# A change to a kernel

A Trainium2 kernel in Tile. Each change is traced through the code before it is run; then its result is given, and at the end why.

## The inputs

From the reference program:

~~~python
D_MODEL = 1024
BATCH = 1
SEQ = 1024
DEPTH = 2
N_MIXERS = 2
CONV_WIDTH = 3
HEAD_DIM = 64
N_Q_HEADS = D_MODEL // HEAD_DIM
N_KV_HEADS = 4
GROUP = N_Q_HEADS // N_KV_HEADS
WINDOW = 128
BLOCK = 128
D_FF = ((8 * D_MODEL // 3 + 255) // 256) * 256
QKV_WIDTH = (N_Q_HEADS + 2 * N_KV_HEADS) * HEAD_DIM
N_CONV_LAYERS = (DEPTH + 1) // 2
N_ATTN_LAYERS = DEPTH // 2
EPS = 1e-6
kernel_name = "hybrid_shortconv_swa_sink_alibi_swiglu"
_drawn_inputs = setup_inputs
def setup_inputs(seed: int = 0) -> dict:
    key = jax.random.key(seed)
    ks = jax.random.split(key, 14)
    f32 = jnp.float32
    d = D_MODEL
    def w(k, shape, fan_in):
        return jax.random.normal(k, shape, f32) * (fan_in ** -0.5)
    return {
        "x": jax.random.normal(ks[0], (BATCH, SEQ, d), f32),
        "conv_w_in": w(ks[1], (N_CONV_LAYERS, d, 3 * d), d),
        "conv_w": w(ks[2], (N_CONV_LAYERS, CONV_WIDTH, d), CONV_WIDTH),
        "conv_w_out": w(ks[3], (N_CONV_LAYERS, d, d), d),
        "attn_w_qkv": w(ks[4], (N_ATTN_LAYERS, d, QKV_WIDTH), d),
        "attn_q_gain": 1.0 + 0.05 * jax.random.normal(ks[5], (N_ATTN_LAYERS, HEAD_DIM), f32),
        "attn_k_gain": 1.0 + 0.05 * jax.random.normal(ks[6], (N_ATTN_LAYERS, HEAD_DIM), f32),
        "attn_sinks": 0.5 * jax.random.normal(ks[7], (N_ATTN_LAYERS, N_Q_HEADS), f32),
        "attn_w_o": w(ks[8], (N_ATTN_LAYERS, N_Q_HEADS * HEAD_DIM, d), N_Q_HEADS * HEAD_DIM),
        "norm_mixer": 1.0 + 0.05 * jax.random.normal(ks[9], (DEPTH, d), f32),
        "norm_ffn": 1.0 + 0.05 * jax.random.normal(ks[10], (DEPTH, d), f32),
        "ffn_w_gate_up": w(ks[11], (DEPTH, d, 2 * D_FF), d),
        "ffn_w_down": w(ks[12], (DEPTH, D_FF, d), D_FF),
    }
def setup_inputs(seed=0):
    import zlib
    import numpy as np
    out = dict(_drawn_inputs(seed))
    spreads = {}
    factors = {'attn_q_gain': 6.288, 'attn_k_gain': 6.275, 'attn_sinks': 200.0}
    for name, (base, spread) in spreads.items():
        noise = np.random.default_rng([zlib.crc32(name.encode()), seed]).standard_normal(out[name].shape)
        drawn = base * np.exp(spread * noise) if base else spread * noise
        out[name] = __import__('jax').numpy.asarray(drawn.astype(out[name].dtype))
    for name, factor in factors.items():
        out[name] = (out[name] * factor).astype(out[name].dtype)
    return out
~~~

## The kernel

This version passes the check below. Parts that the changes do not touch are left out, as marked.

~~~python
import heapq
from collections import deque
from contextlib import ExitStack
from types import SimpleNamespace
import concourse.bass as bass
import concourse.tile as tile
from concourse import mybir
from concourse._compat import with_exitstack
F32 = mybir.dt.float32
F32R = mybir.dt.float32r
AF = mybir.ActivationFunctionType
ALU = mybir.AluOpType
P = 128
D = 1024
T = 1024
NK = D // P
NB = T // P
HD = 64
NH = 16
DFF = 2816
NF = DFF // P
# ... lines 22 to 38 left out
C_ROOM = 368
WARM = 8
KINDS = 7
SUMS = {2: 3, 3: 0, 5: 2, 6: 1}
GROUP = 4
HALF = T // 2
RING = 8
PAIRS = NF // 2
# ... lines 47 to 52 stand in the diff
    sb = ctx.enter_context(tc.tile_pool(name="sb", bufs=1))
    pm = ctx.enter_context(tc.tile_pool(name="pm", bufs=1, space=bass.MemoryType.PSUM))
    dve, act, pool, pe = nc.vector, nc.scalar, nc.gpsimd, nc.tensor
    uid = [0]
    acc_tags = deque(f"acc{i}" for i in range(4))
    def slot(tag, shape=(P, D), dtype=F32, bufs=1):
        uid[0] += 1
        return sb.tile(list(shape), dtype, tag=tag, name=f"{tag}_{uid[0]}", bufs=bufs)
    def pair_slot(tag):
        return slot(tag, (P, 2, D), F32R)
# ... lines 63 to 82 left out
    def plain(ap):
        return ap.bitcast(F32)
# ... lines 85 to 114 left out
    def load_w(src, n, hi_eng=act, lo_eng=dve):
# ... lines 116 to 137 left out
    def product(ps, w, operands, n=None):
# ... lines 139 to 161 left out
    def run(gen):
        for _ in gen:
            pass
    def times(out_t, ps, in1):
        for src, c in ps.parts:
            dve.tensor_tensor(out_t[:, c], src, in1[:, c], ALU.mult)
    cst = slot("cst", (P, C_ROOM))
# ... lines 169 to 173 left out
        slot(tag, bufs=2)
# ... lines 175 to 178 left out
    X = [slot(f"X{k}") for k in range(NK)]
# ... lines 180 to 183 left out
    state = {}
    def finish_x(stage, m, first, hi_eng=act, ss_eng=pool, parts=1):
# ... lines 186 to 204 left out
            ss_eng.tensor_tensor(state["ss"], state["ss"], sq, ALU.add)
# ... lines 206 to 208 left out
        act.activation(y, t, AF.Exp, scale=-0.5)
# ... lines 210 to 224 left out
        ss = state["ss", h]
# ... lines 226 to 238 left out
        def hi():
            v["x"] = parts()
            act.copy(v["x"][:, 0], ss())
# ... lines 242 to 258 left out
        for src, c in ps.parts:
# ... lines 260 to 268 left out
    def conv_layer():
# ... lines 270 to 279 left out
        def load_x(k, c=slice(0, D)):
            nc.sync.dma_start(X[k][:, c], xT[k * P : (k + 1) * P, c])
# ... lines 282 to 285 left out
        for _ in range(WARM):
# ... lines 287 to 314 left out
        line = Line()
        at = line.at
        line.end = -2 * 18 * MM
# ... lines 318 to 320 left out
        rows = [None, None]
# ... lines 322 to 338 left out
        tools = scheme(line, ["G0", "G3", "G6", "G7", "G1", "G2", "G4", "G5"])
        units, bank_at, ring_granule = tools.units, tools.bank_at, tools.ring_granule
        B, put = operands_of(
            line,
            {
                0: ("A0", "A1"),
                1: ("A2", "A3"),
                2: ("XS2", "XS3"),
# ... lines 347 to 352 left out
        unit = 12 * MM
        halves = (lo_half, hi_half)
        plan_ = [("bx", 1), ("bx", 2), ("bx", 3), ("cc", 2), ("bx", 4), ("bx", 5), ("cc", 4), ("bx", 6), ("bx", 7), ("cc", 6)]
        n_units = len(plan_)
# ... lines 357 to 383 left out
        def part(p, odd, h):
            return lambda: X[2 * p + odd][:, halves[h]]
        def t2(p):
            def get():
                if p // 2 not in T2:
                    T2[p // 2] = slot("WL", (P, 2, HALF), bufs=2)
                return T2[p // 2][:, p % 2]
# ... lines 391 to 419 left out
        for _ in range(3 * NK):
            line.work(2, next, c1)
        keep("c1", ps_c1, "G9", line.end + 0.05)
        Y = {}
# ... lines 424 to 441 left out
        def unit_product(u, k, tag, direct):
# ... lines 443 to 446 left out
            ops_of = lambda: B[k]
            w1, w2 = sources(u)
            if not direct:
                src = {0: w1[:, 0], 1: w1[:, 1], 4: w2[:, 1]}
                src = src[k] if k in src else in_sums[u][SUMS[k]]
                ring_granule(4, ops_of, 0, get, start, True, src=src)
            else:
                raw_of = {
                    0: lambda: units[u, "w1"][:, 0],
# ... lines 456 to 463 stand in the diff
            def add(x):
                dve.tensor_tensor(x(), get(), x(), ALU.add)
            s3 = lambda: units[u, "s3"]
            flat = lambda: units[u, "sa"]
            def c22():
                dve.tensor_tensor(s3(), units[u, "b"], s3(), ALU.add)
            if k == 0:
                def f():
# ... lines 472 to 477 stand in the diff
                    at(t + 0.8, gate, j, 0, lambda: sa(0))
            if k == 2:
                if direct:
                    at(t + 0.05, lambda: act.copy(sa(1), get()))
# ... lines 482 to 484 left out
                def f():
                    units[u, "s3"] = slot(f"s{u % 2}", (P, HALF))
                    act.copy(s3(), get())
# ... lines 488 to 496 left out
                def f():
                    if u in (2, 3):
                        units[u, "s3"] = X[2 * u - 2 - 2 * (u == 2)][:, lo_half]
                    else:
                        units[u, "s3"] = slot(f"s{u % 2}", (P, HALF))
                    act.copy(s3(), get())
# ... lines 503 to 513 left out
            if k == 4:
# ... lines 515 to 521 left out
                else:
                    c3 = lambda: X[6][:, lo_half]
                    at(t + 0.05, lambda: act.copy(c3(), get()))
                    for h in (0, 1):
                        at(t + 9.5, gate, j, h, lambda h=h: sa(h))
                        at(t + 12.5, gate, j + 1, h, (c3, s3)[h])
        for k in (0, 1, 6, 5, 2, 3, 4):
# ... lines 529 to 534 stand in the diff
            def load1():
                units[u, "w1"] = slot("WR", (P, 2, 4 * P), bufs=2)
                nc.sync.dma_start(units[u, "w1"], srcs[0])
            def load2():
                units[u, "w2"] = slot("WH", (P, 2, 4 * P), bufs=2)
                nc.sync.dma_start(units[u, "w2"], srcs[1])
            def first():
                a, b = (slot("WL", (P, 2, 4 * P), bufs=2) for _ in range(2))
                units[u, "s", 2], units[u, "s", 3], units[u, "s", 5], units[u, "s", 6] = a[:, 0], a[:, 1], b[:, 0], b[:, 1]
                w1, w2 = units[u, "w1"], units[u, "w2"]
# ... lines 545 to 555 left out
        steady = lambda u, k: unit_product(u, k, {1: "P1", 5: "P0", 6: "P0"}.get(k, "acc"), True)
# ... lines 557 to 585 left out
        taps(0, 0, lambda: R["b0"], t + 53.0)
        taps(0, 1, lambda: R["b0"], t + 55.5)
        back("c1", "G11", t + 48.0)
# ... lines 589 to 651 stand in the diff
    lo_half, hi_half = slice(0, HALF), slice(HALF, T)
    class Line:
        def __init__(self):
# ... lines 655 to 658 left out
        def at(self, t, f, *args):
            self.n += 1
            heapq.heappush(self.heap, (t, self.n, f, args))
# ... lines 662 to 664 left out
        def until(self, t):
            while self.heap and self.heap[0][0] <= t + 1e-6:
                _, _, f, args = heapq.heappop(self.heap)
                f(*args)
        def run(self):
            for t, f, args in self.parts:
# ... lines 671 to 681 stand in the diff
        c = slice(j0 * P, (j0 + n) * P)
        it = {}
        def load():
            raw = slot(raw_tag, (P, 2, 2, 2 * P), bufs=2 if raw_tag == "WL" else 1)[:, :, :, 0 : n * P]
            nc.sync.dma_start(raw[:, 0], w1[:, :, c])
            nc.sync.dma_start(raw[:, 1], w2[:, :, c])
            it["raw"] = raw
# ... lines 689 to 699 stand in the diff
        if line is None:
            load()
# ... lines 702 to 706 left out
            line.at(t + (9.5 if sum_tag else 7.5), store)
    def load_pair(it, tag, w1, w2):
# ... lines 709 to 727 stand in the diff
        )
    def scheme(line, ring_tags):
        at = line.at
        units = {}
        def rooms(tags):
            out_ = []
            for tag in tags:
                if tag in ("WH", "WL"):
                    out_.append(lambda tag=tag: (slot(tag, (P, 2, 4 * P), F32R, bufs=2), tag))
                    continue
                kept = {}
                def one(i, tag=tag, kept=kept):
                    if not kept:
                        kept[0] = slot(tag, (P, 2, 2, 4 * P), F32R)
# ... lines 742 to 748 stand in the diff
        raws = {"n": 0}
        def load_raw(it, src, n):
            raw = slot(("WR", "WH")[raws["n"] % 2], (P, 4 * P), bufs=2)[:, 0 : n * P]
            raws["n"] += 1
            nc.sync.dma_start(raw, src)
            it["raw"] = raw
        def split_granule(it, raw_of, n, room, t, lo_eng=dve, lo_src=None):
            if lo_src is not None:
                split_by_transfer(it, raw_of, n, room, t, lo_src)
                return
            def hi():
                w, it["tag"] = room()
                it["w"] = w
                raw = raw_of()
                it["steps"] = split_steps(w[:, 0, 0 : n * P], w[:, 1, 0 : n * P], raw, lo_eng)
                it["steps"][0]()
            at(t, hi)
            at(t + 0.8, lambda: it["steps"][1]())
        def split_by_transfer(it, raw_of, n, room, t, lo_src):
            def hi():
                it["w"], it["tag"] = room()
                act.copy(it["w"][:, 0, 0 : n * P], raw_of())
# ... lines 771 to 778 left out
        def granule_work(it, n, ops_of, j, bank_of, start, stop, ends=()):
# ... lines 780 to 799 left out
        def ring_granule(n, ops_of, j, bank_of, start, stop, src=None, raw_of=None, room=None, split=True, lo_eng=dve, ends=(), lo_src=None):
            it = {}
            t = line.end
            if src is not None:
                at(t - LEAD - 7.0, load_raw, it, src, n)
                raw_of = lambda: it["raw"]
            if split:
                split_granule(it, raw_of, n, room or ring_room, t - LEAD, lo_eng, lo_src)
            granule_work(it, n, ops_of, j, bank_of, start, stop, ends)
            if split and room is None:
                at(line.end, lambda: ring.append(it["tag"]))
            return it
        def bank_at(u, name, tag):
            def get():
                if (u, name) not in units:
                    units[u, name] = bank(tag)
                return units[u, name]
            return get
        return SimpleNamespace(
            units=units,
            rooms=rooms,
            ring=ring,
            ring_room=ring_room,
            load_raw=load_raw,
            split_granule=split_granule,
            granule_work=granule_work,
            ring_granule=ring_granule,
            bank_at=bank_at,
# ... lines 828 to 850 stand in the diff
        def tail_weights(h, m, t):
            it = {}
            def load():
                it["w"] = Weights()
                it["w"].load(src_of(m), 0, n_op)
            def hi():
                c = slice(0, n_op * P)
                it["w"].alloc()
                it["steps"] = split_steps(it["w"].hi[:, c], it["w"].lo[:, c], it["w"].raw[:, c])
                it["steps"][0]()
# ... lines 861 to 889 left out
        def tail_item(h, m, k0=0):
# ... lines 891 to 895 left out
            def square():
                if layer and h == 0 and m == 0:
                    units["sq"] = slot("A2", (P, 3, HALF))
                if m == 0:
                    state["ss", h] = units["sq"][:, 2] if layer and h == 0 else slot(f"s{h}", (P, HALF))
                    act.activation(state["ss", h], X[m][:, c], AF.Square)
                else:
                    if layer and h == 0:
                        units["sq", h, m] = units["sq"][:, m % 2]
                    else:
                        units["sq", h, m] = slot(f"G{10 + m % 2}", (P, HALF))
                    act.activation(units["sq", h, m], X[m][:, c], AF.Square)
# ... lines 908 to 911 left out
                at(t + (4.3 if later else 1.6), lambda: dve.tensor_tensor(state["ss", h], state["ss", h], units["sq", h, m], ALU.add))
        B, put = operands_of(line, slots)
        def half_chain(h, t):
            def rows():
                units["rows", h] = bank("P2")
                return units["rows", h]
            steps = rms_rows(
# ... lines 919 to 921 left out
                rows,
                lambda: slot("G11", (P, HALF)),
            )
            for d, f in zip((2.3, 2.9, 3.7, 3.75, 5.9), steps):
                at(t + d, f)
# ... lines 927 to 981 stand in the diff
        def t_lo(p):
            return X[2 * p][:, lo_half], X[2 * p][:, hi_half], X[2 * p + 1][:, lo_half], X[2 * p + 1][:, hi_half]
        def sum_t1(p):
            b11, b12, b21, b22 = t_lo(p)
            dve.tensor_tensor(b11, b12, b11, ALU.subtract)
        def sum_t2(p):
            if p % 2 == 0:
                T2[p // 2] = slot("WL", (P, 2, HALF), bufs=2)
            b11, b12, b21, b22 = t_lo(p)
# ... lines 991 to 997 stand in the diff
        for p in range(4):
            at(t, scale, 1, 2 * p)
            at(t + 0.6, scale, 1, 2 * p + 1)
# ... lines 1001 to 1009 left out
        for p in range(4):
            put(5, p, lambda p=p: X[2 * p][:, lo_half], t - 0.8)
            t += 0.9
        for p in range(4):
            at(t, sum_t4, p)
# ... lines 1015 to 1029 stand in the diff
                if (k, u) in early:
                    it = early[k, u]
                    granule_work(it, 4, ops_of, 0, get, start, True)
                    if k < 2:
# ... lines 1034 to 1040 stand in the diff
                    1: lambda: units[u, "w1"][:, 1],
                    4: lambda: units[u, "w2"][:, 1],
                }
                ring_granule(4, ops_of, 0, get, start, True, raw_of=raw_of.get(k) or (lambda: units[u, "s", k]))
            t = line.end
# ... lines 1046 to 1058 stand in the diff
            def c22():
                dve.tensor_tensor(units[u, "s3"], units[u, "b"], units[u, "s3"], ALU.add)
            if k == 3:
                def f():
                    tag = f"s{u % 2}" if u not in (2, 3) else "X0" if u == 2 else "X2"
                    units[u, "s3"] = slot(tag, (P, HALF))
                    act.copy(units[u, "s3"], get())
# ... lines 1066 to 1071 left out
                def f():
                    H[u] = slot(("X4", "X6", "X1", "X3")[u % 4])
                    dve.tensor_tensor(H[u][:, lo_half], get(), sa(0), ALU.mult)
# ... lines 1075 to 1078 left out
            if k == 6:
                at(t + 0.05, lambda: dve.tensor_tensor(sa(1), get(), sa(1), ALU.add))
                at(t + 0.8, lambda: silu(sa(1)))
                at(t + 1.6, lambda: dve.tensor_tensor(H[u][:, hi_half], units[u, "s3"], sa(1), ALU.mult))
                if u % 2:
                    dst = hidden[layer][u // 4]
                    q = u // 2 % 2
                    tt = {}
                    def f():
                        tt["a"], tt["b"] = slot("X5", (P, 2, HALF)), slot("X7", (P, 2, HALF))
                        he = H[u - 1]
# ... lines 1090 to 1096 stand in the diff
                        nc.gpsimd.dma_start(dst[2:4, q].rearrange("k p c -> p k c"), tt["a"])
                        nc.gpsimd.dma_start(dst[4:6, q].rearrange("k p c -> p k c"), tt["b"])
                    at(t + 5.6, f)
                    at(t + 9.2, g)
                    at(t + 11.0, stores)
        def bank_tag(u, k):
            if k == 1:
                return ("P0", "P1", "P3", "P0")[u]
            return "acc" if k in (0, 2, 3, 4) or u > 1 else f"P{u}"
# ... lines 1106 to 1108 left out
        def unit_weights(u, t):
            it = {}
            def load1():
                units[u, "w1"] = slot("WR", (P, 2, 4 * P), bufs=2)
                nc.sync.dma_start(units[u, "w1"], w_gu[layer, u])
            def load2():
                units[u, "w2"] = slot("WH", (P, 2, 4 * P), bufs=2)
                nc.sync.dma_start(units[u, "w2"], w_gu[layer, NF + u])
            def first():
# ... lines 1118 to 1124 stand in the diff
                at(t - 9.3 * unit, load2)
            else:
                at(t - 11.7 * unit, load1)
                at(t - 9.4 * unit, load2)
            at(t - 6.0 * unit, first)
# ... lines 1130 to 1133 left out
        def next_operand(m, h, t):
            c = slice(h * HALF, h * HALF + HALF)
            def hi():
                g = cst[:, C_GAIN + next_stage * NK + m : C_GAIN + next_stage * NK + m + 1]
                if m not in xs:
                    xs[m] = pair_slot(f"XS{m}")
                act.activation(xs[m][:, 0, c], X[m][:, c], AF.Copy, scale=g)
# ... lines 1141 to 1145 left out
        def down_product(u, k, granules):
            m1, m2 = 2 * u, 2 * u + 1
            srcs = {0: w_dn[layer, m1][:, 0], 1: w_dn[layer, m1][:, 1], 4: w_dn[layer, m2][:, 1]}
            src = srcs[k] if k in srcs else down_sums[layer][u][SUMS[k]]
# ... lines 1150 to 1153 left out
            for g in granules:
# ... lines 1155 to 1157 left out
                ring_granule(n, lambda: HB[k], 4 * g, get, k in (0, 1, 5) and g == 0, last, src=src[:, c], ends=ends_ if last and cut else ())
            if not last:
                return
            t = line.end
# ... lines 1162 to 1175 stand in the diff
                at(t + 0.9, lambda: nc.sync.dma_start(xmid[m][:, c], X[m][:, c]))
            if next_stage is None:
                at(t + 0.8, lambda: nc.sync.dma_start(out[m * P : (m + 1) * P, c], X[m][:, c]))
                return
            first = (k, u) in ((1, 0), (5, 0))
            def square():
                sq = slot(f"s{h}", (P, HALF)) if first else slot("WL", (P, HALF), bufs=2)
                act.activation(sq, X[m][:, c], AF.Square)
                if first:
                    state["ss", h] = sq
                else:
                    units["sq", k, u] = sq
            at(t + 0.8, square)
            if not first:
                at(t + 1.6, lambda: dve.tensor_tensor(state["ss", h], state["ss", h], units["sq", k, u], ALU.add))
            if k == 6:
                next_operand(m, h, t + 0.85)
        steady = lambda u, k: unit_product(u, k, {1: "P1", 5: "P0", 6: "P0"}.get(k, "acc"), True)
# ... lines 1194 to 1229 left out
        for i, (m, j, n) in enumerate(pieces):
            weight_sums(
                down_sums[layer][m], w_dn[layer, 2 * m], w_dn[layer, 2 * m + 1], j, n, "X0", "X2" if layer else None, line,
                steady_begins + 12.0 + step * i,
            )
        if layer == 0:
            for i in range(2 * NK):
                split_ahead(i // 2, i % 2, steady_begins + 16.0 + 1.5 * step * i)
        order = ((0, 1, 2), (5, 3, 4), (6, 0, 1), (2, 4, 5), (3, 6, 0), (1, 2, 4), (5, 3, 6))
        slots2 = [[tag for k in ks for tag in slots[k]] for ks in order]
        down = 3 * PAIRS * MM
        staging = deque(["G10", "G11"])
        at(begin - 5 * unit, staging.append, "G8")
        at(begin + 8.5, staging.append, "G9")
        def load_hidden(k, i, t, t_split):
            n = min(2, PAIRS - 2 * i)
            it = {}
            def load():
                it["tag"] = staging.popleft()
                it["raw"] = slot(it["tag"], (P, 2, HALF))[:, 0:n]
# ... lines 1250 to 1256 stand in the diff
                staging.append(it["tag"])
            at(t, load)
            at(t_split, hi)
            at(t_split + 1.2, lo)
        for i, d in enumerate((7.6, 7.0, 4.7, 4.2, 3.2, 1.6)):
# ... lines 1262 to 1266 left out
        def load_x(m):
            X[m] = slot(f"X{m}")
            nc.sync.dma_start(X[m], xres[m])
# ... lines 1270 to 1288 left out
        return SimpleNamespace(xs=xs, ring=ring, begin=begin)
    def attention_layer(line, mixer):
        at = line.at
# ... lines 1292 to 1316 left out
        raw = {}
# ... lines 1318 to 1342 left out
            def hi():
                it["s"] = f(k)
                it["s"][0]()
# ... lines 1346 to 1355 left out
        room = {}
# ... lines 1357 to 1372 left out
            def get():
                if key not in d:
                    d[key] = bank(tag)
                return d[key]
# ... lines 1377 to 1397 left out
        KV = {}
# ... lines 1399 to 1429 left out
            dve.tensor_reduce(KV[b]["ss"], KV[b]["sq"], mybir.AxisListType.X, ALU.add)
# ... lines 1431 to 1488 left out
            dve.tensor_reduce(QC[m]["ss"], QC[m]["x"], mybir.AxisListType.X, ALU.add)
# ... lines 1490 to 1633 left out
        def o_lo(n, part=range(QUAD)):
            for i in part:
                pool.tensor_tensor(o_at(n, i, 1), o_room(n)[:, i * P : (i + 1) * P], plain(o_at(n, i, 0)), ALU.subtract)
        def lead_in(tail_part, tail_item):
# ... lines 1638 to 1813 left out
            def load_again(m):
                X[m] = slot(f"X{m}")
                nc.sync.dma_start(X[m], xmid[m])
# ... lines 1817 to 1825 left out
        channel_mixer(
            1,
            None,
# ... lines 1829 to 1835 stand in the diff
                ("A0", "A1"),
                ("A3", "A4"),
                ("XS0", "XS1"),
                ("XS2", "XS3"),
                ("XS6", "XS7"),
# ... lines 1841 to 1848 left out
def _tiles(w):
    import numpy as np
    k, m = w.shape[0] // P, w.shape[1] // P
    return np.ascontiguousarray(w.reshape(k, P, m, P).transpose(2, 1, 0, 3))
def _pair_tiles(w):
    import numpy as np
    k, m = w.shape[0] // P, w.shape[1] // P
    t = w.reshape(k // 2, 2, P, m, P).transpose(3, 2, 1, 0, 4)
    return np.ascontiguousarray(t).reshape(m, P, 2, k // 2 * P)
# ... lines 1858 to 1881 left out
def _layout(inp):
    import numpy as np
    qkv = inp["attn_w_qkv"][0].reshape(NK, P, -1).transpose(1, 0, 2)
    o_rows = np.arange(NH * HD).reshape(2, 2, QUAD, HD).transpose(0, 2, 1, 3).reshape(-1)
    return {
        "xT": np.ascontiguousarray(inp["x"][0].T),
# ... lines 1888 to 1894 stand in the diff
        "w_gu": np.stack([_pair_tiles(w) for w in inp["ffn_w_gate_up"]]),
        "w_dn": np.stack([_pair_tiles(w) for w in inp["ffn_w_down"]]),
    }
_NAMES = ["xT", "small", "table", "w_in", "w_out", "w_kv", "w_q", "w_o", "w_gu", "w_dn"]
def kernel(**inputs):
# ... lines 1900 to 1904 left out
    args = [
        nc.dram_tensor(f"in_{n}", arrays[n].shape, mybir.dt.from_np(arrays[n].dtype), kind="ExternalInput").ap()
        for n in _NAMES
    ]
    args.append(nc.dram_tensor("out_0", (D, T), F32, kind="ExternalOutput").ap())
# ... lines 1910 to 1913 left out
~~~

## The check

Each version is built for the chip and then run in the instruction-level simulator with its race detector on. The run must end, and the outputs must be finite and agree with the reference within bounds. A version can fail by a data race, a semaphore race, a deadlock, NaN or inf, wrong values, a read of memory that it has not written, or a refusal by the build. The simulator fills memory that was never written with NaN and refuses most reads of bytes that still belong to an earlier tile. Tile gives a tile its slot at its first write; tiles of one tag take their slots in the order in which the code first writes them, while other ready work may be reordered; a deadlock over slots is found when the kernel is built.

## Change 1, to the kernel above

~~~diff
--- before.py
+++ after.py
@@ -47,6 +47,8 @@
 SLOTS = (PAIRS + 1) // 2
 MM = 0.2265
 LEAD = 13.0
+OUT_LOWS = [(k, u) for k in range(KINDS) for u in range(GROUP)]
+FFN_LOWS = [(k, u) for k in range(KINDS) for u in range(GROUP)]
 @with_exitstack
 def trunk_kernel(ctx: ExitStack, tc: tile.TileContext, xT, small, table, w_in, w_out, w_kv, w_q, w_o, w_gu, w_dn, out):
     nc = tc.nc
@@ -456,8 +458,7 @@
                     1: lambda: units[u, "w1"][:, 1],
                     4: lambda: units[u, "w2"][:, 1],
                 }
-                lo_src = {0: w1[:, 0], 1: w1[:, 1], 4: w2[:, 1]}.get(k) if u > GROUP else None
-                ring_granule(4, ops_of, 0, get, start, True, raw_of=raw_of.get(k) or (lambda: units[u, "s", k]), lo_src=lo_src)
+                ring_granule(4, ops_of, 0, get, start, True, raw_of=raw_of.get(k) or (lambda: units[u, "s", k]))
             t = line.end
             def sa(i):
                 return units[u, "sa"][:, halves[i]]
@@ -472,6 +473,10 @@
                     units[u, "sa"] = slot(sa_tags[u])
                     act.copy(sa(0), get())
                 at(t + 0.05, f)
+            if direct and k in (0, 2) and u < n_units - 1:
+                at(t + 0.7, lambda: transfer_behind(ffn_transfers, sa((0, 0, 1)[k])))
+            if not direct and k in (5, 3):
+                at(t + 0.8, lambda: transfer_behind(out_transfers, s3()))
             if k == 1:
                 at(t + 0.05, add, lambda: sa(0))
                 if kind == "cc" and direct:
@@ -529,6 +534,12 @@
             for u in range(GROUP):
                 unit_product(u, k, "acc" if k in (0, 2, 3, 4) else f"P{u % 2}", False)
         group_end = line.end
+        ffn_transfers = deque(sums_by_transfer(first_sums[0], w_gu[0, 0:GROUP], w_gu[0, NF : NF + GROUP]))
+        out_transfers = deque(sums_by_transfer(out_sums, w_out[0:NK:2], w_out[1:NK:2]))
+        def transfer_behind(transfers, src):
+            if transfers:
+                pool.tensor_copy(cst[:, C_ROOM - 1 :], src[:, 0:1])
+                transfers.popleft()()
         def unit_weights(u, t):
             it = {}
             srcs = sources(u)
@@ -589,63 +600,125 @@
         at(t + 58.5, gate_back, 1, "c1")
         back("c0", "G10", t + 60.0)
         at(t + 70.5, gate_back, 0, "c0")
-        z = [None] * NK
-        def split_z(j, tag, h, t):
-            it = {}
-            def hi():
-                if z[j] is None:
-                    z[j] = pair_slot(tag)
-                it["steps"] = split_steps(z[j][:, 0, halves[h]], z[j][:, 1, halves[h]], Y[j][:, halves[h]])
-                it["steps"][0]()
-            at(t, hi)
-            at(t + 0.7, lambda: it["steps"][1]())
-        def load_again(m, t):
+        XR = {}
+        def load_again(i, t):
             def load():
-                X[m] = slot(f"X{m}")
-                load_x(m)
+                both = slot(f"A{2 + i}", (P, 2, D))
+                for e in (0, 1):
+                    m = 2 * i + e
+                    XR[m] = both[:, e]
+                    nc.sync.dma_start(XR[m], xT[m * P : (m + 1) * P])
             at(t, load)
-        def lead_in(part, item):
-            u = n_units - 1
+        def second_product():
+            u9 = n_units - 1
             s = line.end
+            Z, put_z = operands_of(
+                line,
+                {
+                    0: ("A0", "A1"),
+                    1: ("XS2", "XS3"),
+                    2: ("XS4", "XS5"),
+                    3: ("XS6", "XS7"),
+                    4: ("XS0", "XS1"),
+                    5: ("A0", "A1"),
+                    6: ("XS2", "XS3"),
+                },
+            )
+            T2z = {}
+            def y(p, odd, h):
+                return lambda: Y[2 * p + odd][:, halves[h]]
+            def t2z(p):
+                def get():
+                    if p // 2 not in T2z:
+                        T2z[p // 2] = slot("WL", (P, 2, HALF), bufs=2)
+                    return T2z[p // 2][:, p % 2]
+                return get
+            for p in range(4):
+                t = s + (-8.0, -6.5, -5.0, 1.5)[p]
+                put_z(0, p, y(p, 0, 0), t, sign=-1)
+                put_z(1, p, y(p, 1, 0), s + (4.0, 5.5, 7.0, 15.8)[p])
+                t = s + (9.0, 11.0, 13.0, 22.0)[p]
+                at(t, t_sum, y(p, 0, 0), y(p, 0, 1), y(p, 0, 0))
+                at(t + 0.7, t_sum, t2z(p), y(p, 1, 1), y(p, 0, 0))
+                put_z(2, p, t2z(p), t + 1.4)
+                t = s + (25.5, 28.0, 30.5, 33.0)[p]
+                at(t, t_sum, y(p, 0, 1), y(p, 0, 1), y(p, 1, 1))
+                put_z(3, p, y(p, 0, 1), t + 0.7)
+                t = s + (36.0, 38.5, 41.0, 43.5)[p]
+                at(t, t_sum, y(p, 1, 0), y(p, 1, 0), t2z(p))
+                put_z(4, p, y(p, 1, 0), t + 0.7)
+                put_z(5, p, y(p, 0, 0), s + 46.5 + 2.0 * p)
+                put_z(6, p, y(p, 1, 1), s + 55.0 + 2.0 * p, sign=-1)
+            for i in range(4):
+                load_again(i, s + (1.0, 2.0, 6.5, 7.5)[i])
+            def out_product(k, u):
+                m1, m2 = 2 * u, 2 * u + 1
+                srcs = {0: w_out[m1][:, 0], 1: w_out[m1][:, 1], 4: w_out[m2][:, 1]}
+                src = srcs[k] if k in srcs else out_sums[u][SUMS[k]]
+                name = ("w", {1: "d1", 5: "e", 6: "e"}.get(k, "d"))
+                tag = "acc"
+                if k == 1:
+                    tag = ("P1", "P2", "P3", "P1")[u]
+                if k == 5 and u < 2:
+                    tag = f"P{u}"
+                get = bank_at(u, name, tag)
+                ring_granule(4, lambda: Z[k], 0, get, k in (0, 1, 5), True, src=src, lo_src=src if (k, u) in OUT_LOWS else None)
+                t = line.end
+                m, h = {0: (m1, 0), 1: (m1, 0), 2: (m1, 1), 3: (m2, 1), 4: (m2, 0), 5: (m2, 1), 6: (m1, 1)}[k]
+                c = halves[h]
+                op = ALU.subtract if k in (0, 2, 6) else ALU.add
+                at(t + 0.05, lambda: dve.tensor_tensor(XR[m][:, c], XR[m][:, c], get(), op))
+                if k in (0, 2, 3):
+                    return
+                first = (k, u) in ((1, 0), (5, 0))
+                sq = {}
+                def square():
+                    if first:
+                        state["ss", h] = sq["x"] = slot(f"s{h}", (P, HALF))
+                    else:
+                        sq["x"] = slot(f"G{10 + u % 2}", (P, HALF))
+                    act.activation(sq["x"], XR[m][:, c], AF.Square)
+                at(t + 0.8, square)
+                at(t + 0.9, lambda: nc.gpsimd.dma_start(xres[m][:, c], XR[m][:, c]))
+                if not first:
+                    at(t + 1.6, lambda: dve.tensor_tensor(state["ss", h], state["ss", h], sq["x"], ALU.add))
             for k in (2, 5, 3):
-                steady(u, k)
-            part(0, 0, range(4))
-            steady(u, 4)
-            part(0, 1, range(4))
-            steady(u, 6)
-            tags = ("A0", "A1", "A2", "A3", "A4", "A5", "XS4", "XS5")
-            e = line.end - s
-            low = (-6.5, -5.5, 0.2, 1.2, 5.6, 6.6, 8.6, e - 2 * unit + 0.8)
-            high = (-1.5, 8.0, 10.0, e - 1.0, e + 4.0, e + 9.0, e + 14.0, e + 19.0)
-            again = (1.0, 10.0, 12.0, e + 3.5, e + 7.0, e + 12.0, e + 17.0, e + 22.0)
-            for j in range(NK):
-                split_z(j, tags[j], 0, s + low[j])
-                split_z(j, tags[j], 1, s + high[j])
-                load_again(j, s + again[j])
-            return {(0, 0): 4, (0, 1): 4}
+                steady(u9, k)
+            out_product(0, 0)
+            steady(u9, 4)
+            out_product(0, 1)
+            steady(u9, 6)
+            for u in (2, 3):
+                out_product(0, u)
+            for k in range(1, KINDS):
+                for u in range(GROUP):
+                    out_product(k, u)
+                if k == 4:
+                    begin1 = line.end
+            return begin1, line.end
         mixer = channel_mixer(
             0,
             2,
-            lambda m: w_out[m],
-            z,
-            raw_tags=("XS0", "XS1", "XS2", "XS3"),
-            extra_tags=("XS6", "XS7"),
+            None,
+            None,
+            raw_tags=None,
             line=line,
-            lead_in=lead_in,
+            front=SimpleNamespace(ring=tools.ring, x=XR, run=second_product),
             slots=(
+                ("XS6", "XS7"),
                 ("XS0", "XS1"),
+                ("A0", "A1"),
                 ("XS2", "XS3"),
+                ("A2", "A3"),
                 ("XS4", "XS5"),
-                ("A0", "A1"),
-                ("XS6", "XS7"),
-                ("A2", "A3"),
                 ("A4", "A5"),
             ),
         )
         return line, mixer
     xres = [tc.dram_tile((P, T), F32, name=f"xres{m}") for m in range(NK)]
     xmid = [tc.dram_tile((P, T), F32, name=f"xmid{m}") for m in range(NK)]
-    first_sums = [[tc.dram_tile((4, P, 4 * P), F32, name=f"s1_{l}_{u}") for u in range(GROUP)] for l in range(2)]
+    first_sums = [tc.dram_tile((GROUP, 4, P, 4 * P), F32, name=f"s1_{l}") for l in range(2)]
+    out_sums = tc.dram_tile((GROUP, 4, P, 4 * P), F32, name="s3")
     down_sums = [[tc.dram_tile((4, P, PAIRS * P), F32, name=f"s2_{l}_{u}") for u in range(GROUP)] for l in range(2)]
     wo_parts = [tc.dram_tile((2, P, NK * P), F32, name=f"wo{m}") for m in range(NK)]
     hidden = [[tc.dram_tile((KINDS, 2, P, HALF), F32, name=f"h_{l}_{i}") for i in range(SLOTS)] for l in range(2)]
@@ -671,11 +744,11 @@
                 self.until(t)
                 f(*args)
             self.until(1e9)
-    def sums_of(a11, a12, a21, a22, s2, s3, s1, s4):
+    def sums_of(a11, a12, a21, a22, s2, s3, s1, s4, op=ALU.subtract):
         return [
-            lambda: dve.tensor_tensor(s3, a11, a21, ALU.subtract),
-            lambda: dve.tensor_tensor(s2, a22, s3, ALU.subtract),
-            lambda: dve.tensor_tensor(s4, a12, s2, ALU.subtract),
+            lambda: dve.tensor_tensor(s3, a11, a21, op),
+            lambda: dve.tensor_tensor(s2, a22, s3, op),
+            lambda: dve.tensor_tensor(s4, a12, s2, op),
             lambda: dve.tensor_tensor(s1, a21, a22, ALU.add),
         ]
     def weight_sums(dst, w1, w2, j0, n, raw_tag, sum_tag, line=None, t=0.0):
@@ -689,11 +762,11 @@
         def add():
             raw = it["raw"]
             if sum_tag is None:
-                sums_in_place(it, 0, 4)
+                sums_in_place(it, 0, 4, ALU.add)
                 it["s"] = raw.rearrange("p w e c -> p (w e) c")
                 return
             s = it["s"] = slot(sum_tag, (P, 4, 2 * P), bufs=2 if sum_tag == "WL" else 1)[:, :, 0 : n * P]
-            for f in sums_of(raw[:, 0, 0], raw[:, 0, 1], raw[:, 1, 0], raw[:, 1, 1], s[:, 3], s[:, 0], s[:, 2], s[:, 1]):
+            for f in sums_of(raw[:, 0, 0], raw[:, 0, 1], raw[:, 1, 0], raw[:, 1, 1], s[:, 3], s[:, 0], s[:, 2], s[:, 1], ALU.add):
                 f()
         def store():
             nc.gpsimd.dma_start(dst[:, :, c].rearrange("s p c -> p s c"), it["s"])
@@ -709,19 +782,34 @@
         it["raw"] = slot(tag, (P, 2, 2, 4 * P))
         for i, w in enumerate((w1, w2)):
             nc.sync.dma_start(it["raw"][:, i], w)
-    def sums_in_place(it, i=0, n=2):
+    def sums_in_place(it, i=0, n=2, op=ALU.subtract):
         raw = it["raw"]
         a11, a12, a21, a22 = raw[:, 0, 0], raw[:, 0, 1], raw[:, 1, 0], raw[:, 1, 1]
         for o, a, b, op in (
-            (a11, a11, a21, ALU.subtract),
+            (a11, a11, a21, op),
             (a21, a21, a22, ALU.add),
-            (a22, a22, a11, ALU.subtract),
-            (a12, a12, a22, ALU.subtract),
+            (a22, a22, a11, op),
+            (a12, a12, a22, op),
         )[i : i + n]:
             dve.tensor_tensor(o, a, b, op)
     def store_sums(it, dst):
         nc.gpsimd.dma_start(dst.rearrange("s p c -> p s c"), it["raw"].rearrange("p w e c -> p (w e) c"))
-    def split_steps(out_hi, out_lo, raw, lo_eng=dve):
+    def sums_by_transfer(dst, w1, w2):
+        rows = lambda ap: ap.rearrange("u p c -> p u c")
+        s3, s4, s1, s2 = (rows(dst[:, i]) for i in range(4))
+        a11, a12, a21, a22 = (rows(w[:, :, e]) for w in (w1, w2) for e in (0, 1))
+        plan = [(s3, a11), (s1, a21), (s2, a22), (s4, a12), (s3, a21), (s1, a22), (s2, s3), (s4, s2)]
+        steps = []
+        for i, (to, of) in enumerate(plan):
+            how = {"accum_op": ALU.add} if i > 3 else {}
+            steps.append(lambda to=to, of=of, how=how: nc.gpsimd.dma_start(to, of, **how))
+        return steps
+    def split_steps(out_hi, out_lo, raw, lo_eng=dve, sign=1):
+        if sign < 0:
+            return (
+                lambda: act.activation(out_hi, raw, AF.Copy, scale=-1.0),
+                lambda: lo_eng.scalar_tensor_tensor(out_lo, raw, -1.0, plain(out_hi), ALU.mult, ALU.subtract),
+            )
         return (
             lambda: act.copy(out_hi, raw),
             lambda: lo_eng.tensor_tensor(out_lo, raw, plain(out_hi), ALU.subtract),
@@ -742,7 +830,7 @@
                     return kept[0][:, i], tag
                 out_ += [lambda i=i, one=one: one(i) for i in (0, 1)]
             return out_
-        ring = deque(ring_tags)
+        ring = ring_tags if isinstance(ring_tags, deque) else deque(ring_tags)
         def ring_room():
             tag = ring.popleft()
             return slot(tag, (P, 2, 4 * P), F32R), tag
@@ -828,23 +916,23 @@
         )
     def operands_of(line, slots):
         B = {k: [] for k in range(KINDS)}
-        def put(k, p, src, t, lo_eng=dve):
+        def put(k, p, src, t, lo_eng=dve, sign=1):
             it = {}
             def hi():
                 if not B[k]:
                     B[k] = [slot(tag, (P, 2, 2, HALF), F32R) for tag in slots[k]]
                 o = B[k][p // 2][:, p % 2]
-                it["steps"] = split_steps(o[:, 0, :], o[:, 1, :], src(), lo_eng)
+                it["steps"] = split_steps(o[:, 0, :], o[:, 1, :], src(), lo_eng, sign)
                 it["steps"][0]()
             line.at(t, hi)
             line.at(t + 0.9, lambda: it["steps"][1]())
         return B, put
-    def channel_mixer(layer, next_stage, src_of, operands, raw_tags, extra_tags, slots, line, lead_in):
+    def channel_mixer(layer, next_stage, src_of, operands, raw_tags, slots, line, lead_in=None, front=None):
         at = line.at
         n_op = NK
         tail = n_op * 3 * MM
         unit = 12 * MM
-        tools = scheme(line, [f"G{(3 + i) % RING}" for i in range(RING)])
+        tools = scheme(line, front.ring if front else [f"G{(3 + i) % RING}" for i in range(RING)])
         units, rooms, ring, ring_room = tools.units, tools.rooms, tools.ring, tools.ring_room
         load_raw, split_granule, granule_work = tools.load_raw, tools.split_granule, tools.granule_work
         ring_granule, bank_at = tools.ring_granule, tools.bank_at
@@ -927,55 +1015,43 @@
         def scale(h, m):
             c = slice(h * HALF, h * HALF + HALF)
             g = half_gain(layer, m)
-            dve.scalar_tensor_tensor(X[m][:, c], X[m][:, c], g, units["rows", h], ALU.mult, ALU.mult)
-        first_items = lead_in(tail_part, tail_item)
-        begin1 = line.end
-        for m in range(NK):
-            n = first_items.get((0, m), 0)
-            begin1 += (n_op - n) * 3 * MM if n < n_op else 0.0
-        origin = begin1 - 8 * tail
-        begin2 = begin1 + 8 * tail
-        for h in (0, 1):
+            x = front.x[m] if front else X[m]
+            if front and h == 0:
+                X[m] = slot(f"X{m}")
+            dve.scalar_tensor_tensor(X[m][:, c], x[:, c], g, units["rows", h], ALU.mult, ALU.mult)
+        if front:
+            begin1, begin2 = front.run()
+        else:
+            first_items = lead_in(tail_part, tail_item)
+            begin1 = line.end
             for m in range(NK):
-                if first_items.get((h, m), 0) < n_op:
-                    tail_item(h, m, first_items.get((h, m), 0))
-        whole = len(raw_tags) == GROUP
-        early = {(k, u): {} for k in range(3 if whole else 2) for u in range(GROUP)}
-        extra_rooms = rooms(extra_tags) if whole else None
+                n = first_items.get((0, m), 0)
+                begin1 += (n_op - n) * 3 * MM if n < n_op else 0.0
+            begin2 = begin1 + 8 * tail
+            for h in (0, 1):
+                for m in range(NK):
+                    if first_items.get((h, m), 0) < n_op:
+                        tail_item(h, m, first_items.get((h, m), 0))
+        early = {} if front else {(k, u): {} for k in range(2) for u in range(GROUP)}
         pairs = [{} for u in range(GROUP)]
         def first_raw(u, k):
-            if k < 2:
-                return pairs[u]["raw"][:, 0, k]
-            return pairs[u]["raw"][:, 1, 1]
+            return pairs[u]["raw"][:, 0, k]
         def load_first(u):
             if u % 2 == 0:
                 pairs[u]["both"] = slot(raw_tags[u // 2], (P, 2, 2, 4 * P))
             pairs[u]["raw"] = pairs[u - u % 2]["both"][:, u % 2 : u % 2 + 1]
             nc.sync.dma_start(pairs[u]["raw"][:, 0], w_gu[layer, u])
-        for u in range(GROUP):
-            if whole:
-                t = (origin + 4.0, origin + 12.0, begin1 + 1.0, begin1 + 8.0)[u]
-                at(t, load_pair, pairs[u], raw_tags[u], w_gu[layer, u], w_gu[layer, NF + u])
-                d = (0.0, 0.0, 3.0, 4.0)[u]
-                ts = (t + 8.0, t + 10.0, t + 18.0 + 1.5 * d)
-                at(t + 12.0 + d, sums_in_place, pairs[u], 0)
-                at(t + 14.0 + 1.5 * d, sums_in_place, pairs[u], 2)
-                at(t + 15.5 + 1.5 * d, store_sums, pairs[u], first_sums[layer][u])
-            else:
-                at(begin1 + (1.0, 2.0, 6.5, 7.5)[u], load_first, u)
-                ts = [begin1 + 8 * tail * f for f in (0.28 + 0.14 * u, 0.35 + 0.14 * u)]
-            for k in range(len(ts)):
-                split_granule(early[k, u], lambda u=u, k=k: first_raw(u, k), 4, extra_rooms[u] if k == 2 else ring_room, ts[k])
+        for u in range(0 if front else GROUP):
+            at(begin1 + (1.0, 2.0, 6.5, 7.5)[u], load_first, u)
+            for k in (0, 1):
+                split_granule(early[k, u], lambda u=u, k=k: first_raw(u, k), 4, ring_room, begin1 + 8 * tail * (0.28 + 0.14 * u + 0.07 * k))
         half_chain(0, begin1)
-        pace = (1.2, 1.8)[whole]
         t = begin1 + 7.6
         for odd in (0, 1):
-            if odd and whole:
-                pace, t = 1.2, begin1 + 31.0
             for p in range(4):
                 at(t, scale, 0, 2 * p + odd)
-                put(odd, p, lambda p=p, odd=odd: X[2 * p + odd][:, lo_half], t + 0.8)
-                t += 2 * pace
+                put(odd, p, lambda p=p, odd=odd: X[2 * p + odd][:, lo_half], t + 0.8, sign=(-1, 1)[odd])
+                t += 2.4
         half_chain(1, begin2)
         t = begin2 + 7.0
         T2 = {}
@@ -991,7 +1067,7 @@
             dve.tensor_tensor(T2[p // 2][:, p % 2], b22, b11, ALU.subtract)
         def sum_t3(p):
             b11, b12, b21, b22 = t_lo(p)
-            dve.tensor_tensor(b12, b22, b12, ALU.subtract)
+            dve.tensor_tensor(b12, b12, b22, ALU.subtract)
         def sum_t4(p):
             b11, b12, b21, b22 = t_lo(p)
             dve.tensor_tensor(b21, b21, T2[p // 2][:, p % 2], ALU.subtract)
@@ -1015,15 +1091,16 @@
             put(4, p, lambda p=p: X[2 * p + 1][:, lo_half], t + 0.6)
             t += 2.0
         for p in range(4):
-            put(6, p, lambda p=p: X[2 * p + 1][:, hi_half], t - 0.8)
+            put(6, p, lambda p=p: X[2 * p + 1][:, hi_half], t - 0.8, sign=-1)
             t += 1.0
         H = {}
-        def silu(x):
-            state["silu"] = act.activation(x, x, AF.Silu)
+        def silu(x, of=None, sign=-1.0):
+            state["silu"] = act.activation(x, x if of is None else of, AF.Silu, scale=sign)
         def unit_product(u, k, tag, direct):
             name = {0: "a", 1: "b1", 2: "a", 3: "a", 4: "a", 5: "b", 6: "b"}[k]
             get = bank_at(u, name, tag)
-            start = k in (0, 1, 5)
+            seeded = u not in (GROUP - 1, GROUP)
+            start = k in (0, 5) or k == 1 and not seeded
             ops_of = lambda: B[k]
             if u < GROUP:
                 srcs = {0: w_gu[layer, u][:, 0], 1: w_gu[layer, u][:, 1], 4: w_gu[layer, NF + u][:, 1]}
@@ -1034,7 +1111,7 @@
                         at(line.end, lambda: ring.append(it["tag"]))
                 else:
                     src = srcs[k] if k in srcs else first_sums[layer][u][SUMS[k]]
-                    ring_granule(4, ops_of, 0, get, start, True, src=src)
+                    ring_granule(4, ops_of, 0, get, start, True, src=src, lo_src=src if front and (k, u) in FFN_LOWS else None)
             else:
                 raw_of = {
                     0: lambda: units[u, "w1"][:, 0],
@@ -1046,13 +1123,24 @@
             e = {}
             def sa(i):
                 return units[u, "sa"][:, i]
+            def room():
+                units[u, "sa"] = slot(f"G{8 + u % 4}", (P, 2, HALF))
             if k == 0:
                 def f():
-                    units[u, "sa"] = slot(f"G{8 + u % 4}", (P, 2, HALF))
+                    if seeded:
+                        to = bank_at(u, "b1", bank_tag(u, 1) if u < GROUP else "P1")()
+                        act.activation(to, get(), AF.Copy, scale=-1.0)
+                        return
+                    room()
                     act.copy(sa(0), get())
                 at(t + 0.05, f)
-            if k == 1:
-                at(t + 0.05, lambda: dve.tensor_tensor(sa(0), get(), sa(0), ALU.add))
+            if k == 1 and seeded:
+                def f():
+                    room()
+                    silu(sa(0), get(), 1.0)
+                at(t + 0.05, f)
+            elif k == 1:
+                at(t + 0.05, lambda: dve.tensor_tensor(sa(0), sa(0), get(), ALU.subtract))
                 at(t + (unit + 0.7 if direct else 0.8), lambda: silu(sa(0)))
             if k == 2:
                 at(t + 0.05, lambda: act.copy(sa(1), get()))
@@ -1090,7 +1178,7 @@
                         dve.tensor_tensor(tt["b"][:, 1], he[:, hi_half], he[:, lo_half], ALU.subtract)
                         dve.tensor_tensor(tt["a"][:, 0], H[u][:, hi_half], tt["b"][:, 1], ALU.subtract)
                     def g():
-                        dve.tensor_tensor(tt["a"][:, 1], H[u][:, hi_half], H[u - 1][:, hi_half], ALU.subtract)
+                        dve.tensor_tensor(tt["a"][:, 1], H[u - 1][:, hi_half], H[u][:, hi_half], ALU.subtract)
                         dve.tensor_tensor(tt["b"][:, 0], H[u][:, lo_half], tt["a"][:, 0], ALU.subtract)
                     def stores():
                         nc.gpsimd.dma_start(dst[6, q], H[u][:, hi_half])
@@ -1118,7 +1206,7 @@
                 a, b = (slot("WL", (P, 2, 4 * P), bufs=2) for _ in range(2))
                 units[u, "s", 2], units[u, "s", 3], units[u, "s", 5], units[u, "s", 6] = a[:, 0], a[:, 1], b[:, 0], b[:, 1]
                 w1, w2 = units[u, "w1"], units[u, "w2"]
-                it["f"] = sums_of(w1[:, 0], w1[:, 1], w2[:, 0], w2[:, 1], a[:, 0], a[:, 1], b[:, 0], b[:, 1])
+                it["f"] = sums_of(w1[:, 0], w1[:, 1], w2[:, 0], w2[:, 1], a[:, 0], a[:, 1], b[:, 0], b[:, 1], ALU.add)
                 it["f"][0]()
             if u == GROUP:
                 at(t - 9.7 * unit, load1)
@@ -1162,14 +1250,15 @@
             m, h = {0: (m1, 0), 1: (m1, 0), 2: (m1, 1), 3: (m2, 1), 4: (m2, 0), 5: (m2, 1), 6: (m1, 1)}[k]
             c = slice(h * HALF, h * HALF + HALF)
             if cut:
-                at(t - 0.1, lambda: dve.tensor_tensor(X[m][:, c], get(), X[m][:, c], ALU.add))
+                at(t - 0.1, lambda: dve.tensor_tensor(X[m][:, c], X[m][:, c], get(), ALU.subtract))
                 for i, queue in enumerate((nc.sync, nc.scalar)):
                     f = slice(c.start + i * HALF // 2, c.start + (i + 1) * HALF // 2)
                     part = lambda i=i: ends_[i]()[:, 0 : HALF // 2]
-                    at(t + 0.05, lambda f=f, part=part: dve.tensor_tensor(X[m][:, f], part(), X[m][:, f], ALU.add))
+                    at(t + 0.05, lambda f=f, part=part: dve.tensor_tensor(X[m][:, f], X[m][:, f], part(), ALU.subtract))
                     at(t + 0.05, lambda f=f, queue=queue: queue.dma_start(out[m * P : (m + 1) * P, f], X[m][:, f]))
                 return
-            at(t + 0.05, lambda: dve.tensor_tensor(X[m][:, c], get(), X[m][:, c], ALU.add))
+            op = ALU.subtract if k in (0, 2, 6) else ALU.add
+            at(t + 0.05, lambda: dve.tensor_tensor(X[m][:, c], X[m][:, c], get(), op))
             if k in (0, 2, 3):
                 return
             if next_stage is not None:
@@ -1250,7 +1339,7 @@
                 nc.sync.dma_start(it["raw"], hidden[layer][i][k, 0:n].rearrange("j p c -> p j c"))
             def hi():
                 o = HB[k][i] = slot(slots2[k][i], (P, 2, 2, HALF), F32R)
-                it["steps"] = split_steps(o[:, 0:n, 0, :], o[:, 0:n, 1, :], it["raw"])
+                it["steps"] = split_steps(o[:, 0:n, 0, :], o[:, 0:n, 1, :], it["raw"], sign=-1 if k in (0, 6) else 1)
                 it["steps"][0]()
             def lo():
                 it["steps"][1]()
@@ -1829,7 +1918,6 @@
             lambda m: w_o[m],
             xs,
             raw_tags=("A5", "A2"),
-            extra_tags=None,
             line=line,
             lead_in=lead_in,
             slots=(
@@ -1888,7 +1976,7 @@
         "small": _small(inp),
         "table": _table(),
         "w_in": _pair_tiles(inp["conv_w_in"][0]),
-        "w_out": _tiles(inp["conv_w_out"][0]),
+        "w_out": _pair_tiles(inp["conv_w_out"][0]),
         "w_kv": np.ascontiguousarray(qkv[:, :, NH * HD :]),
         "w_q": np.ascontiguousarray(qkv[:, :, : NH * HD]),
         "w_o": _tiles(inp["attn_w_o"][0][o_rows]),
~~~

### Trace

1. Hunks in order.
 - `OUT_LOWS` and `FFN_LOWS`: 28 (k, u) pairs each.
 - Conv `unit_product`: `lo_src` dropped. `transfer_behind` added after k 0 and 2 (direct) and 5 and 3 (group). It writes the last column of `cst`.
 - `ffn_transfers` and `out_transfers`: eight gpsimd DMAs each over DRAM tiles.
 - `lead_in` and `split_z` become `second_product`. Tags A0..A5, XS0..XS7, WL, G10/G11, s0/s1; banks acc, P0..P3.
 - `first_sums` becomes one tile per layer; `out_sums` is new.
 - `sums_of` and `sums_in_place` take an `op` (default subtract); `weight_sums` and the mixer's `unit_weights` pass ADD. `sums_by_transfer` is new; `split_steps` and `put` get `sign`.
 - `channel_mixer`: `front`, T3 reversed, seeded b1 bank, silu scale, down-product signs.
 - `w_out` moves to `_pair_tiles`.

2. Is the algebra with added weights right? New sums: s3=a11+a21, s2=a22+s3, s4=a12+s2, s1=a21+a22. That is the old scheme with row 1 of A negated. Then M1=-a11·b11, M6=s2·T2, M7=-s3·T3, M5=s1·T1, M3=-s4·b22. Operand 0 has sign -1 and gives M1. Operand 6 has sign -1 and gives M3. T3 becomes b12-b22 and gives M7. Operand 1 keeps its sign, so it gives a12·b21. The row-1 outputs come out negated, and `op = ALU.subtract if k in (0, 2, 6)` takes them off: k=0 removes M1, k=1 adds a12·b21, k=2 removes M1+M6, k=6 removes M5+M3. Row 2: k=3 adds M1+M6+M7, k=5 adds M5, k=4 adds the C21 sum, since T4 is stored as b21-T2. Consistent.

3. Does the FFN form follow? Unseeded: `sa(0) - get()` = M1 - a12·b21 = -gate, and silu uses scale -1. k=6 yields -gate for the hi half, scale -1 as well. Seeded: the bank gets -M1, k=1 adds a12·b21, silu scale is 1.0. In the hidden store, `H[u - 1]` hi minus `H[u]` hi is b12-b22 in `tt["a"][:, 1]`, stored as k=3. `load_hidden` negates k 0 and 6. The cut end is a subtract. All agree.

4. Indices of the transfers: dst 0..3 = s3, s4, s1, s2; `SUMS` has 2→3, 3→0, 5→2, 6→1. Plan: s3=a11, s1=a21, s2=a22, s4=a12, then s3+=a21, s1+=a22, s2+=s3, s4+=s2. The last two read finished sums. `rows` gives (128, 4, 512) on both sides. In-place order in `sums_in_place`: a11=s3, a21=s1, a22=s2, a12=s4; the tuple is built before the loop rebinds `op`. Correct.

5. Can an accumulate land before the copy it adds to? The Trainium skill's DMA page says DMAs on one queue are not ordered and that an accumulate beside another access can lose a write. All eight touch DRAM tiles from `tc.dram_tile`, whose WAW and RAW are tracked and turned into semaphore waits, so each accumulate waits for the copy.

6. Are all eight steps issued before use? Out: k 5 and 3 for u 0..3 is 8 events. FFN: k 0 and 2 for u 4..8 is 10 events, 8 used. Both finish before unit 9's last products. `out_sums` is first read for out k=2, at about s+35-20. `sa` and `s3` are written at t+0.05 and read at +0.7 or +0.8; for s3 at k=5 the creating branch is partly left out.

7. `cst[:, C_ROOM - 1 :]` is overwritten. Does a constant live in column 367? The layout lines are left out. `C_ROOM` reads as room for the constants, rounded to 16; nothing printed reads that column.

8. Timeline of `second_product`, unit 12·0.2265=2.718: three steady products end at s+8.15, out(0,0) at 10.9, k=4 at 13.6, out(0,1) 16.3, k=6 19.0, k=0 ends 24.5, then 10.87 per k: 35.3, 46.2, 57.1, 68.0 (`begin1`), 78.8, 89.7. Z[0] is put from s-8 to s+1.5, before 8.15. Z[1] ends 15.8, Z[2] 23.4, Z[3] 33.7, Z[4] 44.2, Z[5] 52.5, Z[6] 61: each before its product. A0 is rewritten at s-8 instead of the old -6.5. Product edges fall at -8.15 and -5.44, so an old A0 reader finished before -6.5 had finished by -8.15. A2..A5 come no earlier than before. XS2 at s+4 follows steady k=2, ended at 2.7. XS5 at 14.4 matches the old `e - 2 * unit + 0.8`.

9. Y sources: T1 overwrites Y even lo from s+9 after put 0. T4 overwrites Y odd lo at 36 after put 1. T3 overwrites Y even hi at 25.5 after T1 used it. Y[7] lo comes from k=4, ended 13.6, and is read at 15.8. Y[6] lo comes from k=1 of unit 9, and is read at 1.5. Y[6] hi ends with k=6 at 19, read at 22. `T2z` takes WL at 9.7; unit 9's last WL split is at 16.3-13+0.8=4.1. Closed.

10. Mixer slots: put 0 on XS6/XS7 at begin1+8.4, Z[3] done. XS0/XS1 at +18, Z[4] done at begin1. A0/A1, XS2/XS3, XS4/XS5 are after begin2. A2..A5 hold XR until `scale(1, ·)`, which precedes puts 4 and 6. X[m] gets a new tile at h=0, whose hi half is first written by h=1 before T sums read it. Square sums: eight per half, the last at begin1+1.6, before the chain's +2.3.

11. Banks in out: acc holds unit 9's a plus d0, d1, then d2, d3 after that is read at 13.6. k=1 takes P1, P2, P3, P1; e takes P0, P1, acc, acc after d. Each `start` is on k 0, 1, 5.

12. Seeding: `start` is false for seeded k=1, and ScalarE writes -M1 in fp32. The Trainium skill's PSUM page says such writes leave `has_written` alone, so a following matmul adds only where the bit is set. Layer 0: P0 and P1 last held e, P3 the mean product of `half_chain`, all full 512-column, 128-partition products, so bits are set. Steady P1 follows u=4's full, started product. Layer 1: P0, P1, P3 after the attention tail; those bank lines are left out.

13. Is the seed traced before k=1's first matmul? It is queued at t+0.05, while the next product starts at t. In the group, three other products lie between for u 0..2. For steady units the order is left out. Step 8 shows conv unit 9's k=0 placed well before its neighbours, and excluding u=4 fits a staggered order where only that unit lacks distance.

14. Operands: `scalar_tensor_tensor` with one immediate on VectorE, SBUF only, is legal. The shared ring deque keeps conv tags flowing into the mixer, each appended at line end. `lo_src=src` uses the existing transfer path with a DRAM slice of the same shape.

15. Weighing: no fault is certain. The riskiest new access is the seeded k=1 matmul; full started products in the same bank close it for layer 0, with layer 1's prior use and the steady order unseen. Column 367 is the next. The forecast is a pass.

Verdict before the run: it passes the check (chance of passing: 77 in 100).

### Result

The version deadlocked.

~~~text
DeadlockException: Deadlock detected!
Tile XS2_1180_7857 (needed by I-7858, InstActivation from kernel.py::1228) is waiting for a slot of tag 'XS2' of pool 'sb' (bufs=1); all of that tag's slots are held by XS2_1153_7714.
Tile WH_1186_7890 (needed by I-7891, InstDMACopy from kernel.py::841) is waiting for a slot of tag 'WH' of pool 'sb' (bufs=2); all of that tag's slots are held by WH_1167_7792, WH_1176_7838.
If the tiles on a line above must be live at the same time, raise bufs= for their tag or give some of them another tag.
  line 1998, in kernel: with tile.TileContext(nc) as tc:
~~~

## Trying a fix

Line 1228 is `act.activation(xs[m][:, 0, c], ...)` in `next_operand`; line 841 is the transfer in `load_raw`. XS2_1180_7857 is the next layer's operand, asked for during down product (6, 0). `slots2[6]` joins `slots[5]`, `slots[3]` and `slots[6]`. The change moved 5 to XS4/XS5 and 3 to XS2/XS3, so `HB[6][2]` sits in XS2, evidently XS2_1153_7714. Products (6, 2) and (6, 3) still read it, but ScalarE waits ahead of their weight splits. Raw weights back up, so WH_1186_7890 waits on both WH slots. Before the change keys 3, 5, 6 were all A tags. A repair must keep XS out of `HB[6]`. Restoring A0/A1 and A2/A3 there, and XS0/XS1 at key 0, serves both layers' shared `order`.

~~~diff
--- before.py
+++ after.py
@@ -706,10 +706,10 @@
             front=SimpleNamespace(ring=tools.ring, x=XR, run=second_product),
             slots=(
+                ("XS0", "XS1"),
                 ("XS6", "XS7"),
-                ("XS0", "XS1"),
+                ("XS2", "XS3"),
                 ("A0", "A1"),
-                ("XS2", "XS3"),
+                ("XS4", "XS5"),
                 ("A2", "A3"),
-                ("XS4", "XS5"),
                 ("A4", "A5"),
             ),
~~~

`HB[4]`, `HB[5]` and `HB[6]` regain their former tag sets, so XS2 to XS7 are free once the k=5 products end. XS0/XS1 follow Z[4], done at `begin1`, before the put at +8.4; XS2/XS3 follow Z[6], done at `begin2`. A2/A3 now serve `put(5, ...)`, likely after the scales that read `XR[0]` to `XR[3]`. The space total is unchanged. Left-out scheduling lines, the seeded banks and column 367 remain the risk of a hidden second fault. Chance of passing: 77 in 100.

The patched version was refused by the build.

~~~text
ValueError: This dma_start needs 65 read and 33 write descriptors per DMA engine (16 in use): one per contiguous run of the last dimension (two reads per run, because it accumulates), plus one for the semaphore. On the nc.gpsimd queue each engine's descriptor ring holds 63 (dynamic_dma_scratch_size / 16 - 1). Split it into several dma_starts, or make the runs longer. Too many descriptors (out, then in_) for APs s3_126 and in_w_out with shapes [128, 4, 512] and [128, 4, 512]; aps [[512, 128], [262144, 4], [1, 512]] and [[1024, 128], [262144, 4], [1, 512]]
  Generated at kernel.py:805
  line 1998, in kernel: with tile.TileContext(nc) as tc:
~~~

### A second try, on top of the first

The build no longer reports the deadlock, so the first fault is gone and one it hid shows. Line 805 is the `dma_start` in `sums_by_transfer`. Its rows have shape [128, 4, 512]; the 4 steps 262144 elements, so there are 512 runs. Sixteen engines take 32 each. A copy needs 33 descriptors, but an accumulate reads twice per run: 64, plus one for the semaphore, makes 65 against 63. The change's four accumulating steps of each plan all have this size, for `out_sums` and `first_sums[0]` alike. A repair has to halve each accumulate along `u`: 2 x 16 + 1 = 33 reads. Both halves must stay in one step, since 12 steps would outnumber the eight out events and ten FFN events that pop them.

~~~diff
--- before.py
+++ after.py
@@ -802,6 +802,12 @@
         steps = []
         for i, (to, of) in enumerate(plan):
-            how = {"accum_op": ALU.add} if i > 3 else {}
-            steps.append(lambda to=to, of=of, how=how: nc.gpsimd.dma_start(to, of, **how))
+            def step(to=to, of=of, i=i):
+                if i < 4:
+                    nc.gpsimd.dma_start(to, of)
+                    return
+                for u in (0, GROUP // 2):
+                    r = slice(u, u + GROUP // 2)
+                    nc.gpsimd.dma_start(to[:, r], of[:, r], accum_op=ALU.add)
+            steps.append(step)
         return steps
     def split_steps(out_hi, out_lo, raw, lo_eng=dve, sign=1):
~~~

Each half needs 33 reads and 17 writes per engine, below 63, and the copies keep 33. The halves cover disjoint rows, and Tile still orders each behind the copy or sum it depends on. All eight steps keep their events. Four more DMAs per plan add waits on the GpSimd queue. A later fault may still be hidden: this refusal came before any numbers were compared, so the seeded banks, column 367 and races remain open. Chance of passing: 77 in 100.

The patched version passed the check.

The passing run confirms the two patches together; no run tested the slot hunk or the split alone with numbers, and the patched version was not run on a chip. They cure both faults. The change is kept, though operand 0 now waits for Z[4] instead of Z[3]. "A repair must keep XS out of `HB[6]`" is too wide: an XS tag there does harm only if its new tile is asked for while products that read the old one still need work queued behind that request. That XS2 is asked for during (6, 0), and which splits queue behind it, rests partly on left-out lines, since `next_operand` is called from them too; the messages show the two waits, not every link between them. "Both halves must stay in one step" is false: an event may pop two. "A repair has to halve each accumulate along `u`" is too strict: any split whose parts each fit the ring would serve.

## Why change 1 failed

A single-slot tag passes on only when its old tile's last reader is done, and that reader may not depend on work that queues behind the request for the new tile. This is how Tile releases tiles. Before the change, no tile of the last down kind shared a tag with the next operands.

The second rule: an accumulating DMA reads its destination too, so each run costs two read descriptors, and their total per engine, with one for the semaphore, must fit the GpSimd ring. Plain copies of that shape fit.

On a chip. The build stops while the instructions are being ordered, so no program exists and nothing reaches a chip.

The trace in hindsight. Step 10 is incomplete. It opens "Mixer slots: put 0 on XS6/XS7" and follows `slots` only through the `put` operands. No step visited the second use, `slots2 = [[tag for k in ks for tag in slots[k]] for ks in order]`, although the line was there to expand. Step 1 did not record that the tags were permuted in `slots` while `order` stayed. Setting the expanded last row beside `xs[m] = pair_slot(f"XS{m}")` would have shown the clash.

Step 4 wrote down the shape (128, 4, 512) and step 6 counted the transfers, but neither counted one transfer's runs per engine. Doubling that count for `accum_op` would have raised the question of the ring's size.

Step 15's "no fault is certain" therefore rested on an incomplete list of slot users and on transfers whose size was never checked.

To carry over. When a change permutes a table of pool tags, expand every table derived from it, and compare each phase's tags with the tiles that the next stage first writes while that phase still has products to run. When it adds an accumulating DMA, count its runs per engine, twice for the reads, add one for the semaphore, and compare the total with the ring.
